# A change to a kernel

A Trainium2 kernel in raw Bass. Each change is traced through the code before it is run; then its result is given, and at the end why.

## The inputs

From the reference program:

~~~python
D_MODEL = 1024
BATCH = 1
SEQ = 512
DEPTH = 2
MLA_HEADS = 8
MLA_NOPE = 64
MLA_ROPE = 32
MLA_V = 64
MLA_Q_RANK = 768
MLA_KV_RANK = 256
DSA_HEADS = 4
DSA_DIM = 64
IDX_HEADS = 8
IDX_DIM = 32
DSA_TOPK_MAX = 256
RET_HEADS = 4
RET_DK = 64
RET_DV = 64
RET_CHUNK = 128
D_FF = 4 * D_MODEL
ROPE_THETA = 10000.0
EPS = 1e-6
Q_BLOCK = 128
MIX_WIDTH = MLA_HEADS * MLA_V + DSA_HEADS * DSA_DIM + RET_HEADS * RET_DV
MLA_COLS = (MLA_Q_RANK, MLA_KV_RANK, MLA_ROPE)
DSA_COLS = (DSA_HEADS * DSA_DIM, DSA_DIM, DSA_DIM, IDX_HEADS * IDX_DIM, IDX_DIM, IDX_HEADS)
RET_COLS = (RET_HEADS * RET_DK, RET_HEADS * RET_DK, RET_HEADS * RET_DV, RET_HEADS * RET_DV)
SPLITS = MLA_COLS + DSA_COLS + RET_COLS
IN_WIDTH = sum(SPLITS)
HEAD_DIM = 64
N_GDN = 6
N_NSA = 6
N_NSA_KV = 2
NSA_REP = N_NSA // N_NSA_KV
N_SB = 4
D_GDN = N_GDN * HEAD_DIM
D_NSA = N_NSA * HEAD_DIM
D_NSA_KV = N_NSA_KV * HEAD_DIM
D_SB = N_SB * HEAD_DIM
D_MIX = D_GDN + D_NSA + D_SB
GDN_CONV = 4
GDN_CHUNK = 64
def setup_inputs(seed=0):
    out = dict(first_inputs(seed))
    for name, value in second_inputs(seed + 1).items():
        if name != "x":
            out[name + "_2"] = value
    return out
def setup_inputs(seed=0):
    import zlib
    import numpy as np
    out = dict(_drawn_inputs(seed))
    spreads = {}
    factors = {'g_q': 6.91,
     'ln_mix_2': 4.99,
     'gdn_norm_2': 25.567,
     'nsa_pe_k_2': 8.0,
     'nsa_norm_2': 64.0,
     'sb_norm_2': 64.0,
     'ln_ffn_2': 7.472,
     'ln_ple_2': 64.0,
     'ple_norm_2': 185.747,
     'ln_final_2': 169.628,
     'nsa_pe_v_2': 8.0}
    for name, (base, spread) in spreads.items():
        noise = np.random.default_rng([zlib.crc32(name.encode()), seed]).standard_normal(out[name].shape)
        drawn = base * np.exp(spread * noise) if base else spread * noise
        out[name] = jnp.asarray(drawn.astype(out[name].dtype))
    for name, factor in factors.items():
        out[name] = (out[name] * factor).astype(out[name].dtype)
    return out
~~~

## The kernel

This version passes the check below. Parts that the changes do not touch are left out, as marked.

~~~python
import math
from contextlib import ExitStack, contextmanager
import numpy as np
import concourse.bass as bass
from concourse import mybir
from concourse.alu_op_type import AluOpType as ALU
F32 = mybir.dt.float32
F32R = mybir.dt.float32r
I32 = mybir.dt.int32
ACT = mybir.ActivationFunctionType
AX = mybir.AxisListType
P = 128
SEQ = 512
TT = SEQ // P
# ... lines 15 to 42 left out
HD = 64
GDN_H, NSA_H, NSA_G, SB_H = 6, 6, 2, 4
# ... lines 45 to 48 left out
N_CMP = (SEQ - CMP_LEN) // CMP_STRIDE + 1
# ... lines 50 to 72 left out
    tiles = rows // P
# ... lines 74 to 99 left out
        self.engine, self.sem, self.count = engine, sem, 0
# ... lines 101 to 108 left out
        self.ps = ctx.enter_context(nc.psum_tensor("ps", [P, 8, BANK], F32))
# ... lines 110 to 118 left out
    def tile(self, name, shape, dt=F32, **where):
        return self.nc.sbuf_tensor(name + self.tag, shape, dt, **where)
# ... lines 121 to 147 left out
        at = {}
# ... lines 149 to 171 left out
class SplitWeights:
    def __init__(self, core, ctx, name, n_chunks, hi_made, lo_made, gain=None, buf=None):
# ... lines 174 to 176 left out
        self.tiles = [0]
# ... lines 178 to 186 left out
    def make_hi(self, act, j):
# ... lines 188 to 192 left out
        src, g, row = self.c.chunk(self.first + j), self.gain.get(j), self.plan[j][0]
        for k in range(self.plan[j][1]):
            if g is None:
                self.c.nc.scalar.copy(self.part(j, 0, k), src[:, k, :]).then_inc(self.hi_made, 1)
# ... lines 197 to 202 left out
        src, g, row = self.c.chunk(self.first + j), self.gain.get(j), self.plan[j][0]
# ... lines 204 to 220 left out
    nc.tensor.matmul(bank, sh, mh, start=start, stop=False)
    nc.tensor.matmul(bank, sh, ml, start=False, stop=False)
    return nc.tensor.matmul(bank, sl, mh, start=False, stop=stop)
def norm_transpose(c, name, src, groups, gain, half, hl, load=None):
    nc = c.nc
    G = len(groups)
# ... lines 227 to 282 left out
def gemm_tokens(c, name, aT, k_tiles, n_chunks, out, add=None, k0=0):
    nc = c.nc
    deep = [q[1][1] for q in c.queue[c.used:]]
    cols, at = [], 0
# ... lines 287 to 295 left out
    with ExitStack() as ctx, c.stage(name, "hi", "lo", "filled", "act_kept", "dve_kept") as (
# ... lines 297 to 324 left out
        def keep(engine, n, scalar):
            _, _, n0, width = w.plan[cols[n][0]]
            for t in range(TT):
# ... lines 328 to 334 left out
                if scalar:
                    nc.scalar.copy(out(t, n0, width), bank).then_inc(act_kept, 1)
# ... lines 337 to 370 left out
def transpose_tiles(c, name, jobs, also_pool=None, also_act=None, first_dve=None, wait_source=None, by_dve=None,
# ... lines 372 to 378 left out
    def halves(i, dst):
# ... lines 380 to 383 left out
    with c.stage(name, "turned", "act_kept", "dve_kept", "made", "acted", goes_on=goes_on) as (
# ... lines 385 to 389 left out
        def kept(engine, i):
            if i in by_dve:
                engine.wait_ge(dve_kept, by_dve.index(i) + 1)
            else:
                engine.wait_ge(act_kept, by_act.index(i) + 1)
# ... lines 395 to 433 left out
        def _(dve):
            if first_dve is not None:
                first_dve(dve, made)
            for i, (src, m, dst, scale) in enumerate(jobs):
                if i in split:
                    dve.wait_ge(act_kept, by_act.index(i) + 1)
# ... lines 440 to 449 left out
def transpose_split(c, name, src, hl, n):
    nc = c.nc
    with c.stage(name, "turned", "his") as (block, turned, his):
# ... lines 453 to 459 left out
        def _(act):
            for k in range(n):
                act.wait_ge(turned, k + 1)
                nc.scalar.copy(hl[:, 0, k, :], c.banks(k)).then_inc(his, 1)
# ... lines 464 to 468 left out
def relu_squared_gemm(c, name, hl, F, u):
    nc = c.nc
    per_chunk, deep = 4, DM // P // 4
    with ExitStack() as ctx:
        r = ctx.enter_context(c.tile(name + "r", [P, 4, SEQ], F32))
        y = ctx.enter_context(c.tile(name + "y", [P, 4, SEQ], F32))
        with c.stage(name, "hi", "lo", "filled", "relu_done", "squared", "his", "los") as (
# ... lines 476 to 501 left out
            def _(act):
                made = 0
                for g in range(F // per_chunk):
# ... lines 505 to 507 left out
                    for b in range(per_chunk):
# ... lines 509 to 516 left out
                        if f:
                            act.wait_ge(squared, f)
                            nc.scalar.copy(u[:, 0, f - 1, :], y[:, (f - 1) % 4, :]).then_inc(his, 1)
                act.wait_ge(squared, F)
                nc.scalar.copy(u[:, 0, F - 1, :], y[:, (F - 1) % 4, :]).then_inc(his, 1)
# ... lines 522 to 543 left out
class TokenSplit:
    def __init__(self, c, hl, src, turned, his, los):
        self.c, self.hl, self.src = c, hl, src
# ... lines 547 to 554 left out
        bank = self.c.banks(2 * t + b).rearrange("p (k n) -> p k n", n=P)
        part = lambda half: self.hl[:, half, 4 * b:4 * b + 4, t * P:(t + 1) * P]
        return bank, part(0), part(1)
    def high(self, act, t):
        for b in range(2):
            bank, hi, _ = self.views(t, b)
            act.wait_ge(self.turned, 2 * t + b + 1)
            self.c.nc.scalar.copy(hi, bank).then_inc(self.his, 1)
# ... lines 563 to 577 left out
        self.ssq, self.rstd, self.junk, self.xn, self.half = scaled or (None,) * 5
    def piece(self, pe, n, j, t):
        w, c = self.w, self.c
        row, kt, _, width = w.plan[j]
# ... lines 582 to 722 left out
        for i, (half, t) in enumerate(pairs_of_tiles(0, 1)):
# ... lines 724 to 733 left out
    def __init__(self, c, ssq, rstd, half, junk, sems, order=(0, 1, 2, 3)):
        self.c, self.ssq, self.rstd, self.half, self.junk, self.order = c, ssq, rstd, half, junk, order
# ... lines 736 to 757 left out
class Projection:
    def __init__(self, c, w, cols, aT, out, sems, free, ready, rstd=None, bank=None, act_tiles=(0, 2)):
        self.c, self.w, self.cols, self.aT, self.out, self.rstd = c, w, cols, aT, out, rstd
        self.bank = bank or (lambda n, t: (n % 2) * TT + t)
# ... lines 762 to 767 left out
        row, kt, _, width = w.plan[j]
# ... lines 769 to 784 left out
    def wait_kept(self, pe, n, t):
        if t in self.act_tiles:
            pe.wait_ge(self.act_kept, len(self.act_tiles) * n + self.act_tiles.index(t) + 1)
        else:
            pe.wait_ge(self.dve_kept, len(self.dve_tiles) * n + self.dve_tiles.index(t) + 1)
# ... lines 790 to 833 left out
class IndexSearch:
# ... lines 835 to 840 left out
    def tile(self, t):
        return self.score[:, SCORE_AT[t]:SCORE_AT[t] + (t + 1) * P]
# ... lines 843 to 845 left out
        both = self.rows[:, :, 0:I_WI].rearrange("p t (h d) -> p t h d", d=IDX_D)
# ... lines 847 to 860 left out
    def keep_queries(self, act, banks):
        act.wait_ge(self.turned, 1)
        self.c.nc.scalar.copy(self.qiT[:, 0, :], self.c.banks(banks[0]))
        self.c.nc.scalar.copy(self.qiT[:, 1, :], self.c.banks(banks[1])).then_inc(self.act_kept, 1)
# ... lines 865 to 1200 left out
class DeltaGates:
    def __init__(self, c, zab, rows, half, qkv, g, a, e, ea, norm, sq, sems):
        self.c, self.zab, self.rows, self.half, self.qkv, self.g = c, zab, rows, half, qkv, g
# ... lines 1204 to 1206 left out
        W = GDN_H * HD
# ... lines 1208 to 1269 left out
    def total(self, dve, t):
        dve.wait_ge(self.squared, t + 1)
        self.c.nc.vector.tensor_reduce(self.norm[:, t, :], self.sq[:, t % 2, :].rearrange("p (h d) -> p h d", d=HD),
                                       AX.X, ALU.add).then_inc(self.summed, 1)
# ... lines 1274 to 1280 left out
    def scale(self, dve):
        nc, H = self.c.nc, GDN_H
# ... lines 1283 to 1288 left out
        nc.vector.tensor_tensor(self.q4, self.q4, wide(self.norm[:, :, 0:H]), ALU.mult).then_inc(self.normed, 1)
        nc.vector.tensor_tensor(self.k4, self.k4, wide(self.norm[:, :, H:]), ALU.mult).then_inc(self.normed, 1)
        nc.vector.tensor_tensor(self.v4, self.v4, wide(self.g["beta"]), ALU.mult).then_inc(self.normed, 1)
def projections_b(c, hl, cols, rows, half, proj, zab, qkv, g, sT, scratch, cos, sin, pos_i, small_loads, end):
# ... lines 1293 to 1302 left out
    with ExitStack() as ctx:
# ... lines 1304 to 1309 left out
        with c.stage("bin", "hi", "lo", "final_meaned", "final_rooted", "final_rows",
# ... lines 1311 to 1401 left out
            def keep_turned_act(act, f):
                act.wait_ge(c_turned, f + 1)
                nc.scalar.copy(*turned_view(f)).then_inc(c_act, 1)
# ... lines 1405 to 1697 left out
class ReluSquared:
# ... lines 1699 to 1723 left out
    def high(self, act, f):
        act.wait_ge(self.squared, self.base + f + 1)
        self.c.nc.scalar.copy(self.u[:, 0, f, :], self.y[:, f % 4, :]).then_inc(self.his, 1)
# ... lines 1727 to 1842 left out
class ConvGate:
# ... lines 1844 to 1880 left out
        cw, a, bank = self.weight(f), self.acc[:, (self.all + f) % 4, :], self.c.banks(f % 8)
# ... lines 1882 to 1902 left out
    def high(self, act, m):
        act.wait_ge(self.timed, self.base + m + 1)
        self.c.nc.scalar.copy(self.u[:, 0, m, :], self.silus[:, m, :]).then_inc(self.his, 1)
# ... lines 1906 to 1935 left out
class LayerTail:
# ... lines 1937 to 1940 left out
        self.ssq, self.rstd, self.junk, self.half, self.row, self.row_dram = ssq, rstd, junk, half, row, row_dram
# ... lines 1942 to 1951 left out
    def high_p(self, act):
        for k in range(2):
            act.wait_ge(self.p_turned, k + 1)
            self.c.nc.scalar.copy(self.pT[:, 0, k, :], self.c.banks(k)).then_inc(self.p_his, 1)
# ... lines 1956 to 1977 left out
        row, kt = w.plan[j][0:2]
# ... lines 1979 to 2090 left out
def out_and_conv_feed_forward(c, mix, hl, cols, rows, half, p_dram, u, acc, silus, ple, pT, ple_row,
# ... lines 2092 to 2095 left out
    with ExitStack() as ctx:
# ... lines 2097 to 2104 left out
        with c.stage("bff", "hi", "lo", "mix_turned", "mix_his", "mix_los", "out_filled", "out_added", "squares",
# ... lines 2106 to 2198 left out
            def _(dve):
# ... lines 2200 to 2207 left out
                for n, parts in enumerate(down[1].parts):
# ... lines 2209 to 2217 left out
def rope(eng, step, x, cos, sin, tmp, heads, half):
    shape = [P, TT, heads, half]
    x1, x2 = x[:, :, :, 0:half], x[:, :, :, half:2 * half]
    cb = cos.unsqueeze(2).broadcast_to(shape)
    sb = sin.unsqueeze(2).broadcast_to(shape)
# ... lines 2223 to 2252 left out
        self.outs_kept, self.q_his, self.q_los, self.sums, self.gated = sems
# ... lines 2254 to 2267 left out
def softmax_attention(c, name, heads, meanwhile=None, beside=None, ready=None, guest=None,
# ... lines 2269 to 2272 left out
    with ExitStack() as ctx:
# ... lines 2274 to 2281 left out
        with c.stage(name, "scores", "maxed", "probs", "turned", "probsT", "outs", "kept", "step", "pool_step",
# ... lines 2283 to 2289 left out
            def _(pe):
                for i in range(U + 4):
                    if i < U:
# ... lines 2293 to 2303 left out
                        for n, (q, k) in enumerate(pairs):
# ... lines 2305 to 2311 left out
                    if 0 <= u < U:
# ... lines 2313 to 2315 left out
                        elif guest is not None:
                            guest.wait_turn(pe)
                        elif front is not None:
                            front.wait_turn(pe, u)
                        for j in range(units[u][1] + 1):
                            ins = nc.tensor.transpose(c.ps[:, 4 + u % 2, j * P:(j + 1) * P],
                                                      p[:, u % 3, j * P:(j + 1) * P], c.ident)
                        ins.then_inc(turned, 1)
                    u = i - 4
                    if 0 <= u < U:
# ... lines 2326 to 2329 left out
                        elif u % TT == 0 and front is not None:
# ... lines 2331 to 2340 left out
            def _(dve):
                step = Steps(dve, step_sem)
                for i in range(U + 5):
                    if i < U:
# ... lines 2345 to 2350 left out
                        nc.vector.tensor_reduce(negmax[:, i % 8:i % 8 + 1], c.ps[:, i % NS, 0:nk],
                                                AX.X, ALU.max, negate=True).then_inc(maxed, 1)
# ... lines 2353 to 2357 left out
                    if 0 <= u < U and u % TT == TT - 1:
                        h = units[u][0]
                        head, w = heads[h], weight[:, h % 2, :]
                        wide = w.unsqueeze(2).broadcast_to([P, TT, HD])
# ... lines 2362 to 2371 left out
            def _(act):
                for i in range(U + 3):
# ... lines 2374 to 2387 left out
                    if 0 <= u < U:
# ... lines 2389 to 2392 left out
                        nc.scalar.copy(pT[:, u % 2, 0:nk], c.ps[:, 4 + u % 2, 0:nk]).then_inc(probsT, 1)
def retention(c, name, qT, kT, v, decay, out, gate, g_ret, var, beside, queries,
# ... lines 2395 to 2397 left out
    with c.stage(name, "dots", "inners", "outs", "kept", "step", "squares", "q_his", "q_los", "sums", "gated",
# ... lines 2399 to 2401 left out
        def _(pe):
            def dot_pairs(k):
# ... lines 2404 to 2409 left out
                for b in range(2):
                    r = slice(HD * b, HD * (b + 1))
# ... lines 2412 to 2414 left out
            def out_of(h):
# ... lines 2416 to 2418 left out
                elif h == 0:
# ... lines 2420 to 2435 left out
        def _(dve):
# ... lines 2437 to 2448 left out
            for h in range(RET_H):
                dve.wait_ge(squares, h + 1)
                nc.vector.tensor_reduce(var[:, :, h], sq[:, h], AX.X, ALU.add).then_inc(sums, 1)
# ... lines 2452 to 2459 left out
        def _(act):
# ... lines 2461 to 2466 left out
            for h in range(RET_H):
# ... lines 2468 to 2470 left out
                nc.scalar.copy(out[:, :, h, :], o).then_inc(kept, 1)
    return kept, q_his, q_los, sums, gated
def group_norm(nc, pool, step, out, gate, sums, half):
    shape = [P, TT, RET_H, HD]
    wide = lambda r: r.unsqueeze(3).broadcast_to(shape)
    step(nc.gpsimd.tensor_scalar(sums, sums, 1.0 / HD, EPS, ALU.mult, ALU.add))
    step(nc.gpsimd.tensor_tensor(sums, sums, half[:, 0:1].unsqueeze(2).broadcast_to([P, TT, RET_H]), ALU.pow))
    step(nc.gpsimd.tensor_tensor(out, out, wide(sums), ALU.mult))
    step(nc.gpsimd.tensor_tensor(out, out, gate, ALU.mult))
def head_norm(c, name, src, heads, gain, dst, half, center=False, gate=None, scratch=None):
    nc = c.nc
    shape = [P, TT, heads, HD]
    with ExitStack() as ctx:
# ... lines 2484 to 2486 left out
        with c.stage(name, "summed", "power", "rstd", "step") as (
                block, summed, power, rstd, step_sem):
            @block.gpsimd
            def _(pool):
# ... lines 2491 to 2493 left out
                nc.gpsimd.tensor_tensor(
                    ssq, ssq, half[:, 0:1].unsqueeze(2).broadcast_to([P, TT, heads]),
                    ALU.pow).then_inc(rstd, 1)
            @block.vector
            def _(dve):
                step = Steps(dve, step_sem)
                z = src
                if center:
                    step(nc.vector.tensor_reduce(mean[:], src, AX.X, ALU.add))
                    step(nc.vector.tensor_scalar(mean[:], mean[:], -1.0 / HD, None, ALU.mult))
                    step(nc.vector.tensor_tensor(y, src, mean[:].unsqueeze(3).broadcast_to(shape), ALU.add))
                    z = y
                step(nc.vector.tensor_tensor(sq, z, z, ALU.mult))
                nc.vector.tensor_reduce(ssq, sq, AX.X, ALU.add).then_inc(summed, 1)
# ... lines 2508 to 2514 left out
                nc.vector.tensor_tensor(dst, sq, ssq.unsqueeze(3).broadcast_to(shape), ALU.mult)
class RotationTables:
# ... lines 2517 to 2522 left out
    def vector(self, dve):
# ... lines 2524 to 2536 left out
        step(nc.vector.tensor_tensor(ang[:], pos[:].unsqueeze(2).broadcast_to(shape),
                                     self.inv.unsqueeze(1).broadcast_to(shape), ALU.mult))
# ... lines 2539 to 2553 left out
def conv_gemm(c, name, hl, widths, taps, weight, acc, silu_out, times=None):
# ... lines 2555 to 2558 left out
    blocks = sum(sizes)
    F, u = times or (blocks, None)
    with ExitStack() as ctx, c.stage(name, "hi", "lo", "filled", "convolved", "silus", "step", "timed",
# ... lines 2562 to 2568 left out
        def _(pe):
            for g, size in enumerate(sizes):
                if starts[g] + size > 8:
                    pe.wait_ge(convolved, starts[g] + size - 8)
                for j in range(g * deep, (g + 1) * deep):
                    row, kt = w.plan[j][0:2]
                    for b in range(size):
                        for k in range(kt):
                            if b == 0:
                                w.wait_tile(pe, j, k)
                            s = slice(b * P, (b + 1) * P)
# ... lines 2580 to 2585 left out
                        elif row + kt == 8:
                            ins.then_inc(filled, 1)
        @block.vector
        def _(dve):
# ... lines 2590 to 2595 left out
            for g, size in enumerate(sizes):
# ... lines 2597 to 2619 left out
            for m in range(max(0, blocks - F - 2), blocks - F):
                low(m)
        @block.scalar
        def _(act):
            def high(m):
                if m >= 0:
                    act.wait_ge(timed, m + 1)
                    nc.scalar.copy(u[:, 0, m, :], silu_out(m)).then_inc(his, 1)
            made = 0
            for g, size in enumerate(sizes):
# ... lines 2630 to 2638 left out
            if F < blocks:
                high(blocks - F - 1)
        if F < blocks:
            @block.gpsimd
            def _(pool):
                pool.wait_ge(silus, F)
                for f in range(F, blocks):
# ... lines 2646 to 2691 left out
class HeadNorm:
    def __init__(self, nc, src, gain, half, sq, ssq, sems):
        self.nc, self.src, self.gain, self.half, self.sq, self.ssq = nc, src, gain, half, sq, ssq
# ... lines 2695 to 2698 left out
    def total(self, dve):
        dve.wait_ge(self.squared, 1)
        self.nc.vector.tensor_reduce(self.ssq, self.sq, AX.X, ALU.add).then_inc(self.summed, 1)
    def weigh(self, dve, t):
        dve.wait_ge(self.summed, 1)
        self.nc.vector.tensor_tensor(self.src[:, t], self.src[:, t], self.gain.broadcast_to([P] + self.shape[2:]),
                                     ALU.mult).then_inc(self.squared, 1)
    def root(self, pool):
        pool.wait_ge(self.summed, 1)
        self.nc.gpsimd.tensor_scalar(self.ssq, self.ssq, 1.0 / HD, EPS, ALU.mult, ALU.add).then_inc(self.powered, 1)
        pool.wait_ge(self.powered, 1)
        self.nc.gpsimd.tensor_tensor(self.ssq, self.ssq, self.half[:, 0:1].unsqueeze(2).broadcast_to(self.shape[0:3]),
                                     ALU.pow).then_inc(self.powered, 1)
    def scale(self, dve):
        dve.wait_ge(self.powered, 2)
        dve.wait_ge(self.squared, 1 + TT)
        self.nc.vector.tensor_tensor(self.src, self.src, self.ssq.unsqueeze(3).broadcast_to(self.shape), ALU.mult)
def delta_inverse(c, name, g, kT, kbT, qT, LT, attnT, dec, X, XT, whole, Y, M, norm_of, z4, z_gain, fade_keys):
    nc = c.nc
    H = GDN_H
    sizes = [2, 4, 8, 16, 32, 64]
    units = [(s, h) for s in sizes for h in range(H)]
    U, both = len(units), len(units) - H
    sl = [slice(t * P, (t + 1) * P) for t in range(TT)]
    four = lambda m: m.unsqueeze(1).broadcast_to([P, TT, P])
    by4 = lambda a: a.rearrange("p (t n) -> p t n", t=TT)
    W = TT * HD
    low, high = slice(0, HD), slice(HD, P)
# ... lines 2727 to 2732 stand in the diff
                 "powered") as (
            block, rows, row_masked, decays, dots, decayed, LT_made, cleared, cut, started, turned, X_kept, Ys, Y_kept,
            Zs, masked, XT_grown, M_turned, X_grown, *norm_sems):
        norm = norm_of(norm_sems)
# ... lines 2737 to 2745 stand in the diff
                if h >= 2:
                    pe.wait_ge(X_kept, h - 1)
                turn(6 + h % 2, XT[:, h, :]).then_inc(turned, 1)
            for h in range(H):
                b, pair = HD * (h % 2), h // 2
                if h >= 2:
                    pe.wait_ge(decays, h - 1)
                for t in range(TT):
                    ins = nc.tensor.matmul(c.ps[:, h % 2, sl[t]], g["gcum"][:, t, h:h + 1].broadcast_to([P, P]),
                                           c.ident, start=True, stop=True)
                ins.then_inc(rows, 1)
                if h >= 2:
                    pe.wait_ge(LT_made, h - 1)
                for bank, rhs in ((2, kbT), (4, qT)):
                    for t in range(TT):
                        ins = nc.tensor.matmul(c.ps[:, bank + h % 2, sl[t]], kT[b:b + HD, pair, sl[t]],
                                               rhs[b:b + HD, pair, sl[t]], start=True, stop=True)
                ins.then_inc(dots, 1)
                if h >= 3:
                    turn_start(h - 3)
            for h in range(H - 3, H):
                turn_start(h)
            for i in range(U + 4):
                if i < U:
                    s, h = units[i]
                    if i < H:
                        pe.wait_ge(X_kept, i + 1)
                    else:
                        pe.wait_ge(X_grown, i - H + 1)
                    if i >= 2:
                        pe.wait_ge(Y_kept, i - 1)
# ... lines 2777 to 2790 stand in the diff
                    s, h = units[u]
                    pe.wait_ge(Y_kept, u + 1)
                    if u >= 2:
# ... lines 2794 to 2807 stand in the diff
                    pe.wait_ge(masked, m + 1)
                    if m >= 2:
                        pe.wait_ge(X_grown, m - 1)
                    turn(4 + m % 2, M[:, m % 8, :]).then_inc(M_turned, 1)
        @block.scalar
        def _(act):
            def keep_start(h):
                act.wait_ge(turned, h + 1)
                nc.scalar.copy(X[:, h, :], c.ps[:, 6 + h % 2, 0:W]).then_inc(X_kept, 1)
            for h in range(H):
                act.wait_ge(row_masked, h + 1)
                if h >= 2:
                    act.wait_ge(decayed, h - 1)
                for t in range(TT):
                    ins = nc.scalar.activation(dec[:, h % 2, sl[t]], c.ps[:, h % 2, sl[t]], ACT.Exp,
                                               bias=g["minus_g"][:, t, h:h + 1])
                ins.then_inc(decays, 1)
                if h >= 3:
                    keep_start(h - 3)
            for h in range(H - 3, H):
                keep_start(h)
            for i, (s, h) in enumerate(units):
# ... lines 2830 to 2841 stand in the diff
                dve.wait_ge(rows, h + 1)
                r = by4(c.banks(h % 2))
                nc.vector.tensor_tensor(r, r, four(c.cst("inclT")), ALU.add).then_inc(row_masked, 1)
            mask_rows(0)
            for h in range(H):
                if h + 1 < H:
                    mask_rows(h + 1)
                dve.wait_ge(decays, h + 1)
                dve.wait_ge(dots, h + 1)
                d = dec[:, h % 2, :]
# ... lines 2852 to 2860 stand in the diff
                    s, h = units[i]
                    dve.wait_ge(Zs, i + 1)
                    if s == HD:
                        nc.vector.tensor_scalar(whole4[low, h, :, high], by4(c.ps[low, 2 + i % 2, 0:W]), -1.0, None,
                                                ALU.mult).then_inc(masked, 1)
                    else:
                        if i >= 8:
                            dve.wait_ge(XT_grown, i - 7)
                            dve.wait_ge(M_turned, i - 7)
                        nc.vector.tensor_tensor(by4(M[:, i % 8, :]), by4(c.ps[:, 2 + i % 2, 0:W]),
                                                c.cst(f"high{s}").unsqueeze(1).broadcast_to([P, TT, HD]), ALU.mult
                                                ).then_inc(masked, 1)
                m = i - 2
                if 0 <= m < both:
                    h = units[m][1]
                    dve.wait_ge(M_turned, m + 1)
                    if m < H:
                        dve.wait_ge(X_kept, m + 1)
                    else:
                        dve.wait_ge(X_grown, m - H + 1)
                    nc.vector.tensor_tensor(X[:, h, :], X[:, h, :], c.ps[:, 4 + m % 2, 0:W], ALU.add
                                            ).then_inc(X_grown, 1)
                if i == 6:
                    norm.square(dve)
                if i == 9:
                    norm.total(dve)
                if 11 <= i < 11 + TT:
                    norm.weigh(dve, i - 11)
                if i == 18:
                    norm.scale(dve)
        @block.gpsimd
        def _(pool):
            nc.gpsimd.memset(whole4[high, :, :, low], 0.0).then_inc(cleared, 1)
            pool.wait_ge(cleared, 1)
            for i in range(TT):
                fade_keys(pool, i)
            for h in range(H):
                xt = by4(XT[:, h, :])
                pool.wait_ge(cut, h + 1)
                nc.gpsimd.tensor_tensor(xt, xt, c.cst("ident64").unsqueeze(1).broadcast_to([P, TT, HD]), ALU.add
# ... lines 2901 to 2903 left out
            for i, (s, h) in enumerate(units):
                if i == 14:
                    norm.root(pool)
                if 20 <= i < 20 + TT:
                    t = i - 20
                    nc.gpsimd.tensor_tensor(z4[:, t], z4[:, t], z_gain.broadcast_to([P, H, HD]), ALU.mult)
                if s == HD:
                    continue
                pool.wait_ge(masked, i + 1)
                if i >= H:
                    pool.wait_ge(XT_grown, i - H + 1)
                else:
                    pool.wait_ge(started, i + 1)
                nc.gpsimd.tensor_tensor(XT[:, h, :], XT[:, h, :], M[:, i % 8, :], ALU.add).then_inc(XT_grown, 1)
def delta_scan(c, name, g, XT, attnT, qeT, vb, minus_wT, vn, out, z4, half):
    nc = c.nc
    H = GDN_H
    A = H // 2
    sl = [slice(t * P, (t + 1) * P) for t in range(TT)]
    own = lambda h: slice(h * HD, (h + 1) * HD)
    two = lambda pair: slice(pair * P, (pair + 1) * P)
    halves = [(slice(b * HD, (b + 1) * HD), b) for b in range(2)]
    with ExitStack() as ctx:
        sb = lambda n, s: ctx.enter_context(c.tile(name + n, s, F32))
        S, faded = sb("S", [P, 2, A, P]), sb("faded", [P, A, HD])
        sq, ssq = sb("sq", [P, 2, H, HD]), sb("ssq", [P, TT, H])
        with c.stage(name, "ws", "ws_kept", "news", "news_kept", "outs", "outs_kept", "grown", "states", "cleared",
# ... lines 2931 to 2934 left out
            def _(pe):
                for pair in range(A):
                    for h in (2 * pair, 2 * pair + 1):
                        b = HD * (h % 2)
                        for t in range(TT):
                            ins = nc.tensor.matmul(c.ps[b:b + HD, pair, sl[t]], g["kbe"][:, t, own(h)],
                                                   XT[:, h, sl[t]], start=True, stop=True)
                    ins.then_inc(ws, 1)
                for t in range(TT):
# ... lines 2944 to 2948 left out
                    for pair in range(A):
# ... lines 2950 to 2952 left out
                        for h in (2 * pair, 2 * pair + 1):
                            ins = nc.tensor.matmul(c.ps[:, new, own(h)], XT[:, h, sl[t]], vb[:, t, own(h)],
# ... lines 2955 to 2959 left out
                    if t < TT - 1:
                        for h in range(H):
# ... lines 2962 to 2976 left out
            def _(act):
# ... lines 2978 to 2980 left out
                for t in range(TT):
                    o = c.ps[:, (4, 7)[t % 2], 0:H * HD].rearrange("p (h d) -> p h d", d=HD)
# ... lines 2983 to 2986 left out
                    nc.scalar.copy(out[:, t], o).then_inc(outs_kept, 1)
            def wide(t):
                return ssq[:, t, :].unsqueeze(2).broadcast_to([P, H, HD])
            @block.gpsimd
            def _(pool):
                nc.gpsimd.memset(S[:], 0.0).then_inc(cleared, 1)
                for t in range(TT):
# ... lines 2994 to 2997 left out
                    nc.gpsimd.tensor_tensor(ssq[:, t, :], ssq[:, t, :], half[:, 0:H], ALU.pow).then_inc(powered, 1)
# ... lines 2999 to 3005 left out
            def _(dve):
                by_pair = g["etot"].rearrange("p t (a b) -> p t a b", b=2)
                def total(t):
                    dve.wait_ge(squared, t + 1)
                    nc.vector.tensor_reduce(ssq[:, t, :], sq[:, t % 2], AX.X, ALU.add).then_inc(summed, 1)
                dve.wait_ge(cleared, 1)
                for t in range(TT):
# ... lines 3013 to 3015 left out
                    nc.vector.tensor_copy(vn[:, t % 2, :], c.ps[:, (3, 6)[t % 2], 0:H * HD]).then_inc(news_kept, 1)
# ... lines 3017 to 3027 left out
                    if t >= 1:
                        for r, b in halves:
                            ins = nc.vector.tensor_tensor(
                                faded[r], S[r, t % 2, :, r], by_pair[r, t, :, b].unsqueeze(2).broadcast_to([HD, A, HD]),
# ... lines 3032 to 3037 left out
                    for r, b in halves:
# ... lines 3039 to 3045 left out
class CompressedTail:
# ... lines 3047 to 3049 left out
    def __init__(self, c, tiles, work, queries, gates, out, score_at, sems, wait_kept):
# ... lines 3051 to 3053 left out
        (self.scores, self.step_sem, self.centred, self.exps, self.masked, self.p_turned, self.p_kept, self.outs,
# ... lines 3055 to 3071 left out
    def tensor(self, pe, i):
        c, nc = self.c, self.c.nc
        for a, at in enumerate(self.turned_at):
            if i == at:
                pe.wait_ge(self.masked, 1)
                if a:
                    pe.wait_ge(self.outs_kept, a)
                for t in range(TT):
                    ins = nc.tensor.transpose(c.ps[0:2 * NW, self.BANK, t * P:(t + 1) * P],
                                              self.s[:, a, t].rearrange("p b n -> p (b n)"), c.ident)
# ... lines 3082 to 3090 left out
    def scalar(self, act, i):
        nc = self.c.nc
        if i in self.HIGH_AT:
            self.queries.high(act, 2 + self.HIGH_AT.index(i)).then_inc(self.q_his, 1)
# ... lines 3095 to 3097 left out
        for a, at in enumerate(self.turned_at):
            if i == at:
                act.wait_ge(self.p_turned, a + 1)
                nc.scalar.copy(self.pT[:, a, :], self.c.ps[0:2 * NW, self.BANK, :]).then_inc(self.p_kept, 1)
# ... lines 3102 to 3104 left out
    def by_tile(self, m):
        return m.rearrange("p (t n) -> p t n", n=N_CMP).unsqueeze(2).broadcast_to([P, TT, 2, N_CMP])
    def vector(self, dve, i):
# ... lines 3108 to 3113 left out
        if i in self.LOW_AT:
            self.query_low(dve, 2 + self.LOW_AT.index(i))
        if i == self.ADD_AT:
            dve.wait_ge(self.scores, 1)
            dve.wait_ge(self.padded, 3)
            for a in range(NSA_H // 2):
                bank, at = self.score_at(a)
                ins = nc.vector.tensor_tensor(
                    self.s[:, a, :, :, 0:N_CMP], c.ps[:, bank, at:at + TT * 2 * NW].rearrange(
                        "p (t b n) -> p t b n", t=TT, b=2)[:, :, :, 0:N_CMP], self.by_tile(c.cst("cmp_neg")), ALU.add)
            step(ins)
        if i == self.LEAST_AT:
            step(nc.vector.tensor_reduce(self.each, self.flat, AX.X, ALU.max))
            nc.vector.tensor_tensor(self.flat, self.flat, self.each.unsqueeze(2).broadcast_to(wide),
                                    ALU.subtract).then_inc(self.centred, 1)
        if i == self.SEEN_AT:
            dve.wait_ge(self.exps, 1)
            for a in range(NSA_H // 2):
                ins = nc.vector.tensor_tensor(self.s[:, a, :, :, 0:N_CMP], self.s[:, a, :, :, 0:N_CMP],
                                              self.by_tile(c.cst("cmp_seen")), ALU.mult)
            ins.then_inc(self.masked, 1)
        if i == self.SUM_AT:
            dve.wait_ge(self.masked, 1)
            step(nc.vector.tensor_reduce(self.each, self.flat, AX.X, ALU.add))
# ... lines 3138 to 3142 left out
        for a, at in enumerate(self.turned_at):
            if i == at + 3:
                dve.wait_ge(self.outs, a + 1)
                nc.vector.tensor_tensor(self.out[:, :, 2 * a:2 * a + 2, :], c.banks(self.BANK).rearrange(
                    "p (t b d) -> p t b d", t=TT, b=2), self.st[:, a].unsqueeze(3).broadcast_to([P, TT, 2, HD]),
                                        ALU.mult).then_inc(self.outs_kept, 1)
                dve.wait_ge(self.outs_kept, a + 1)
def turned_and_compressed(c, name, turns, pads, w2, pe_tiles, kv2T, qT, queries, gates, out, mask_product, ctx):
# ... lines 3151 to 3154 left out
    H, G, N = NSA_H, NSA_G, N_CMP
# ... lines 3156 to 3159 left out
    A = H // 2
# ... lines 3161 to 3168 left out
    with c.stage(name, "turned", "act_kept", "dve_kept", "pe_here", "biased", "silus", "small", "small_kept",
                 "scores", "step", "centred", "exps", "masked", "p_turned", "p_kept", "outs", "outs_kept", "padded", "q_his", "q_los",
                 goes_on=True) as (
            block, turned, act_kept, dve_kept, pe_here, biased, silus, small, small_kept, scores, step_sem, centred,
            exps, masked, p_turned, p_kept, outs, outs_kept, padded, q_his, q_los):
        def wait_kept(engine, i):
            if i in by_dve:
                engine.wait_ge(dve_kept, by_dve.index(i) + 1)
            else:
                engine.wait_ge(act_kept, by_act.index(i) + 1)
        work = kv2T[:].rearrange("p i g n -> p (i g n)")
        tail = CompressedTail(c, (s[:], st[:], pT, vc),
# ... lines 3181 to 3183 left out
                              (scores, step_sem, centred, exps, masked, p_turned, p_kept, outs, outs_kept, padded,
                               q_his, q_los, pe_here, small_kept), wait_kept)
        def own_half(f):
            return slice(HD * (f % 2), HD * (f % 2 + 1))
        def halves(i):
# ... lines 3189 to 3194 left out
        def _(pool):
            for at, pad in enumerate([kc[:], vc[:], s[:]] + pads):
# ... lines 3197 to 3203 left out
        def _(pe):
            def turn(i):
# ... lines 3206 to 3208 left out
                for t in range(TT):
                    part, twice = src(t)
                    dst = c.ps[:, i % 4, t * P:(t + 1) * P]
                    if twice:
                        for r in (0, HD):
                            ins = nc.tensor.matmul(dst[r:r + HD], part, c.ident, start=True, stop=True)
                    else:
                        ins = nc.tensor.transpose(dst, part, c.ident)
# ... lines 3217 to 3261 left out
        def _(act):
            def keep(i):
                act.wait_ge(turned, i + 1)
                if i in split:
                    ins = nc.scalar.copy(turns[i][1].hi, c.ps[:, i % 4, :])
                else:
                    for dst, src in halves(i):
# ... lines 3269 to 3272 left out
            def silu(i):
                act.wait_ge(c.chunk_used, first + i + 1)
                nc.scalar.copy(bias[:, i:i + 1], hid_ps[i][:, 0, NB - 1:NB]).then_inc(biased, 1)
# ... lines 3276 to 3294 left out
        def _(dve):
            def keep(i):
                dve.wait_ge(turned, i + 1)
                if i in split:
                    dve.wait_ge(act_kept, by_act.index(i) + 1)
# ... lines 3300 to 3304 left out
                else:
                    for dst, src in halves(i):
# ... lines 3307 to 3313 left out
            for a, b in zip(mask_product, (c.ident, c.causal)):
# ... lines 3315 to 3318 left out
            def spread(dst, src):
                for at, group in dst:
                    n = at.shape[1]
                    ins = nc.vector.tensor_copy(at, src[:, group].unsqueeze(1).broadcast_to(
# ... lines 3323 to 3327 left out
            for b in range(2):
                r, ones = slice(HD * b, HD * (b + 1)), group_of(b).index(1)
# ... lines 3330 to 3336 left out
            for b in range(2):
                r, ones = slice(NW * b, NW * b + N), group_of(b).index(1)
# ... lines 3339 to 3346 left out
def stick_breaking(c, name, qT, kT, v, out, other):
# ... lines 3348 to 3350 left out
    with ExitStack() as ctx:
# ... lines 3352 to 3356 left out
        xo, gain, half = other
# ... lines 3358 to 3360 left out
        with c.stage(name, "squared", "summed", "powered", "hidden", "dots", "masked", "act_step", "logs", "softs", "suffix", "sums", "joined", "weights",
                     "outs", "kept") as (block, squared, summed, powered, hidden, dots, masked, act_step, logs, softs, suffix, sums, joined,
                                         weights, outs, kept):
            @block.tensor
            def _(pe):
                for i in range(U + 8):
                    if i < U:
                        h, j = units[i]
                        b, pair = HD * (h % 2), h // 2
                        if i >= 4:
                            pe.wait_ge(masked, i - 3)
# ... lines 3372 to 3376 left out
                    if 0 <= u < U:
# ... lines 3378 to 3382 left out
                        ins = nc.tensor.matmul(bank, c.cst("minus_from"), sp_[:, h % 2, j, 0:SEQ - j * P],
# ... lines 3384 to 3412 left out
            def _(act):
                nc.scalar.preload_act_table_set("natural_log_exp_and_others")
                for i in range(U + 3):
                    if i < U:
# ... lines 3417 to 3419 left out
                        act.wait_ge(masked, i + 1)
# ... lines 3421 to 3436 left out
            def _(dve):
                nc.vector.tensor_copy(hide[:, 0:P], c.cst("strictT")).then_inc(hidden, 1)
                nc.vector.memset(hide[:, P:], 0.0).then_inc(hidden, 1)
                dve.wait_ge(hidden, 2)
                for i in range(U + 3):
                    if i < U:
# ... lines 3443 to 3446 left out
                        nc.vector.tensor_tensor(z[:, i % 3, 0:w], c.ps[:, i % 4, 0:w], hide[:, 0:w],
                                                ALU.add).then_inc(masked, 1)
# ... lines 3449 to 3467 left out
                    if 4 <= i < 4 + TT:
                        t = i - 4
                        dve.wait_ge(squared, t + 1)
                        nc.vector.tensor_reduce(ssq[:, t], sq[:, t], AX.X, ALU.add).then_inc(summed, 1)
# ... lines 3472 to 3536 left out
        same = here // (2 * s) == there // (2 * s)
# ... lines 3538 to 3546 left out
        where, at = {}, 0
# ... lines 3548 to 3552 left out
def first_block(c, d, cst, layers=DEPTH):
# ... lines 3554 to 3558 left out
    half = cst("half")
# ... lines 3560 to 3578 left out
def first_layer(c, gains, g_ret, tables, decay, half, first_loads, late_load, last):
# ... lines 3580 to 3585 left out
    with ExitStack() as ctx2:
# ... lines 3587 to 3592 left out
        with ExitStack() as ctx3:
# ... lines 3594 to 3614 left out
            def centre_values(dve, done, i):
                rv = heads(A_RV, RET_H, RET_D)
                if i == 8:
                    nc.vector.tensor_reduce(vsum[:], rv, AX.X, ALU.add).then_inc(done, 1)
# ... lines 3619 to 3690 left out
    at, where = 0, {}
# ... lines 3692 to 3699 left out
def second_block(c, d, cst, pos_i, layers=DEPTH):
    c.cst, c.tag = cst, ""
    half = cst("half")
# ... lines 3703 to 3805 left out
def gated_delta(c, mix, zab, qkv, g, rows, half):
    nc = c.nc
    W = GDN_H * HD
# ... lines 3809 to 3811 left out
    with ExitStack() as ctx:
# ... lines 3813 to 3821 left out
        for src, dst in ((qkv[:, :, W:2 * W], kT), (qkv[:, :, 0:W], qT), (g["kb"], kbT), (g["qe"], qeT)):
# ... lines 3823 to 3837 left out
        LT, attnT, XT = (work[:, 6 * i:6 * i + 6, :] for i in (0, 1, 3))
# ... lines 3839 to 3844 left out
        with ExitStack() as ctx1:
            sb1 = lambda n, s: ctx1.enter_context(c.tile("b_" + n, s, F32))
            sq, ssq = sb1("sbsq", [P, TT, SB_H, HD])[:], sb1("sbssq", [P, TT, SB_H])[:]
            delta_inverse(c, "dinv", g, kT, kbT, qT, LT, attnT, dec, half_X, half_XT, XT,
                          packed(hT[:, 0:2, :], 4), packed(hT[:, 2:6, :], 8),
                          lambda sems: HeadNorm(nc, out_s, rows["sb_norm"].unsqueeze(1), half, sq, ssq, sems), z4,
# ... lines 3851 to 3853 left out
def program(nc, d, out):
# ... lines 3855 to 3857 left out
    with ctx:
        c = Core(nc, ctx)
        pos = c.sb("pos_i", [P, TT], I32)
        for which, where in (("a", where_a), ("b", where_b)):
            with nc.sbuf_tensor("const_" + which, [P, width(where)], F32) as ct:
                cst = lambda n, ct=ct, where=where: ct[:, where[n][0]:where[n][1]]
# ... lines 3864 to 3938 left out
~~~

## The check

Each version is built for the chip and then run in the instruction-level simulator with its race detector on. The run must end, and the outputs must be finite and agree with the reference within bounds. A version can fail by a data race, a semaphore race, a deadlock, NaN or inf, wrong values, a read of memory that it has not written, or a refusal by the build. The simulator fills memory that was never written with NaN and refuses most reads of bytes that still belong to an earlier tile.

## Change 1, to the kernel above

~~~diff
--- before.py
+++ after.py
@@ -2727,6 +2727,9 @@
     halves = (low, high)
     ps = lambda bank, t, r: c.ps[r, bank, t * HD:(t + 1) * HD]
     tile = lambda a, t, r: a[r, t * HD:(t + 1) * HD]
+    swapped = lambda t, r: (2 * (t // 2) + halves.index(r), halves[t % 2])
+    blocks = [(t + b, halves[(b + d) % 2]) for t in range(0, TT, 2) for d in range(2) for b in range(2)]
+    two_by_two = lambda a: a.rearrange("p (t b n) -> p t b n", b=2, n=HD)
     LT4, whole4 = (a.rearrange("p h (t n) -> p h t n", t=TT) for a in (LT, whole))
     with c.stage(name, "rows", "row_masked", "decays", "dots", "decayed", "LT_made", "cleared", "cut", "started", "turned",
                  "X_kept", "Ys", "Y_kept", "Zs", "masked", "XT_grown", "M_turned", "X_grown", "squared", "summed",
@@ -2737,9 +2740,8 @@
         @block.tensor
         def _(pe):
             def turn(bank, src):
-                for t in range(TT):
-                    for r in halves:
-                        ins = nc.tensor.matmul(ps(bank, t, r), tile(src, t, r), c.ident[r, r], start=True, stop=True)
+                for a in range(0, W, P):
+                    ins = nc.tensor.transpose(c.ps[:, bank, a:a + P], src[:, a:a + P], c.ident)
                 return ins
             def turn_start(h):
                 pe.wait_ge(started, h + 1)
@@ -2777,14 +2779,13 @@
                     else:
                         pe.wait_ge(decays, H)
                         pe.wait_ge(LT_made, H)
-                    for t in range(TT):
+                    for t, r in blocks:
                         if s < HD:
-                            for r in halves:
-                                ins = nc.tensor.matmul(ps(i % 2, t, r), LT4[r, h, t, r], tile(X[:, h, :], t, r),
-                                                       start=True, stop=True)
-                        else:
-                            ins = nc.tensor.matmul(ps(i % 2, t, high), LT4[low, h, t, high], tile(X[:, h, :], t, low),
-                                                   start=True, stop=True)
+                            ins = nc.tensor.matmul(ps(i % 2, *swapped(t, r)), LT4[r, h, t, r],
+                                                   tile(X[:, h, :], t, r), start=True, stop=True)
+                        elif r == low:
+                            ins = nc.tensor.matmul(ps(i % 2, *swapped(t, high)), LT4[low, h, t, high],
+                                                   tile(X[:, h, :], t, low), start=True, stop=True)
                     ins.then_inc(Ys, 1)
                 u = i - 2
                 if 0 <= u < U:
@@ -2794,14 +2795,14 @@
                         pe.wait_ge(masked, u - 1)
                     if u >= H:
                         pe.wait_ge(XT_grown, u - H + 1)
-                    for t in range(TT):
+                    for t, r in blocks:
+                        at = swapped(t, r)
                         if s < HD:
-                            for r in halves:
-                                ins = nc.tensor.matmul(ps(2 + u % 2, t, r), tile(Y[:, u % 4, :], t, r),
-                                                       tile(XT[:, h, :], t, r), start=True, stop=True)
-                        else:
-                            ins = nc.tensor.matmul(ps(2 + u % 2, t, low), tile(Y[:, u % 4, :], t, high),
-                                                   tile(XT[:, h, :], t, high), start=True, stop=True)
+                            ins = nc.tensor.matmul(ps(2 + u % 2, *at), tile(Y[:, u % 4, :], *at),
+                                                   tile(XT[:, h, :], *at), start=True, stop=True)
+                        elif r == high:
+                            ins = nc.tensor.matmul(ps(2 + u % 2, t, low), tile(Y[:, u % 4, :], *at),
+                                                   tile(XT[:, h, :], *at), start=True, stop=True)
                     ins.then_inc(Zs, 1)
                 m = i - 4
                 if 0 <= m < both:
@@ -2830,12 +2831,15 @@
                 act.wait_ge(Ys, i + 1)
                 if i >= 4:
                     act.wait_ge(Zs, i - 3)
-                r = slice(0, P) if s < HD else high
-                nc.scalar.copy(Y[r, i % 4, :], c.ps[r, i % 2, 0:W]).then_inc(Y_kept, 1)
-                if s == HD:
+                if s < HD:
+                    nc.scalar.copy(Y[:, i % 4, :], c.ps[:, i % 2, 0:W]).then_inc(Y_kept, 1)
+                else:
+                    nc.scalar.copy(two_by_two(Y[:, i % 4, :])[:, :, 1, :], two_by_two(c.ps[:, i % 2, 0:W])[:, :, 1, :]
+                                   ).then_inc(Y_kept, 1)
                     act.wait_ge(XT_grown, i - H + 1)
-                    for r in halves:
-                        nc.scalar.copy(whole4[r, h, :, r], by4(XT[r, h, :]))
+                    for b, r in enumerate(halves):
+                        for a, half in enumerate(halves):
+                            nc.scalar.copy(whole4[r, h, a::2, r], two_by_two(XT[half, h, :])[:, :, b, :])
         @block.vector
         def _(dve):
             def mask_rows(h):
@@ -2852,9 +2856,11 @@
                 nc.vector.tensor_tensor(LT[:, h, :], c.banks(2 + h % 2), d, ALU.mult).then_inc(decayed, 1)
                 nc.vector.tensor_tensor(attnT[:, h, :], c.banks(4 + h % 2), d, ALU.mult).then_inc(LT_made, 1)
                 dve.wait_ge(LT_made, h + 1)
-                for r in halves:
-                    ins = nc.vector.tensor_tensor(by4(XT[r, h, :]), LT4[r, h, :, r],
-                                                  c.cst("high1")[r].unsqueeze(1).broadcast_to([HD, TT, HD]), ALU.mult)
+                for b, r in enumerate(halves):
+                    for a, half in enumerate(halves):
+                        ins = nc.vector.tensor_tensor(
+                            two_by_two(XT[half, h, :])[:, :, b, :], LT4[r, h, a::2, r],
+                            c.cst("high1")[r].unsqueeze(1).broadcast_to([HD, TT // 2, HD]), ALU.mult)
                 ins.then_inc(cut, 1)
             for i in range(U + 2):
                 if i < U:
~~~

### Trace

1. Hunks in order.
 - Hunk 1 adds `swapped`, `blocks` and `two_by_two`.
 - Hunk 2: `turn` becomes two 128-column transposes per head instead of eight 64x64 matmuls. It touches PSUM banks 6/7 and 4/5.
 - Hunk 3: the Y products (banks 0/1) go to swapped positions.
 - Hunk 4: the Z products (banks 2/3) read Y and XT at swapped positions. For `s == HD` they write `(t, low)`.
 - Hunk 5: ACT keeps Y with a new view for `s == HD`, and moves XT into `whole4` with four copies instead of two.
 - Hunk 6: DVE makes the first XT with four multiplies instead of two, shape [64, 2, 64].
 - No semaphore is added or removed.

2. Helpers.
 - `swapped(0, low)` = (0, low) and `swapped(0, high)` = (1, low).
 - `swapped(1, low)` = (0, high) and `swapped(1, high)` = (1, high). `swapped(2, high)` = (3, low).
 - Applied twice it returns its argument, so it is a permutation of the eight blocks.
 - `blocks` for t=0 gives (0,low), (1,high), (0,high), (1,low); for t=2 it gives (2,low), (3,high), (2,high), (3,low). All eight appear once.
 - `halves` is defined just above. The loop name `half` shadows no parameter of `delta_inverse`.

3. Does the first XT land in the swapped layout?
 - With r = halves[b] and `a::2`, the source is LT block (2g+a, b).
 - The destination is `two_by_two(XT[half, h, :])[:, :, b, :]`: rows half a, chunk 2g+b, which is `swapped(2g+a, r)`.
 - Shapes are [64, 2, 64] on all three operands. Both SBUF inputs start on `r`, so they share a quadrant. The VectorE rule on two SBUF inputs is met, and the output may start elsewhere, as the printed `whole4[low, h, :, high]` write from banks on `low` does for columns only.
 - Is an output on other partitions legal here? The VectorE section of the Trainium skill judges input and output start quadrants separately and only delays the instruction. Partition starts are 0 and 64, with 64 rows each. No printed rule refuses it.
 - The four writes cover all 128 rows by 256 columns, so the pool's `ident64` add meets no unwritten byte. Only the fourth write raises `cut`; the DVE queue is strict FIFO, and the two-write form signalled in the same way.

4. Does `turn` carry swapped XT to natural X?
 - For a=0, source rows b and chunk b' go to output rows b' and chunk b.
 - The XT block stored at (1, low), natural (0, high), goes to (0, high). For a=128 the same holds with chunks 2 and 3.
 - X is therefore natural, with each block transposed. Output columns are 0..255 of one bank, which is what `keep_start` reads as `0:W`.
 - Each transpose is fp32 into fp32 PSUM with the [128,128] identity. It starts its own group and nothing accumulates afterwards. `ins` is the last of two in-order PE instructions.
 - The sources are fully written: XT by step 3 and the ident add before `started`, M by the full-partition DVE multiply before `masked`.

5. Y for s=2, h=0, i=0.
 - Block (0, high) is `LT4[high, 0, 0, high]` against `X[high, chunk 0]`, both on partitions 64..127. The output is bank 0, rows 0..63, chunk 1.
 - Stationary and moving operands share partitions for every block, and the output width is 64. All eight positions are filled once, so `copy(Y[:, i % 4, :], c.ps[:, i % 2, 0:W])` reads only written words. Y is swapped.
 - Bank reuse: at i=2 the PE waits for `Y_kept` >= 1, which frees bank 0. Slot 0 of Y at i=4 waits for `Zs` >= 1. Both waits still cover the complete footprint.

6. Z for s<HD, u=0.
 - Output `ps(2, *at)` is Y(at) transposed times XT(at), with both operands and the output on the same half. Natural Y and natural XT of the same (t, r) meet at `at`, so Z is swapped.
 - `M` takes Z with `high{s}` broadcast over the four chunks. XT and M then add in the same layout, and `turn(4 + m % 2, M…)` brings M back to natural for `X += …`.
 - Is the mask the same in both partition halves? Its construction is left out. A natural-layout block in either half needed the same 64x64 mask, because each 64-row chunk is the same problem. The name `ident64`, spread over both halves, fits that reading.

7. Last round, s=64, i=30..35.
 - Y: `elif r == low` gives four matmuls, `LT4[low, h, t, high]` by X(t, low), into `swapped(t, high)` = (1,low), (1,high), (3,low), (3,high).
 - ACT copies chunk index 1 of each pair on all 128 rows: exactly those four blocks. Even chunks are neither copied nor read.
 - Z: `elif r == high` reads Y and XT at (1,low) for t=0, (1,high) for t=1, (3,low) for t=2 and (3,high) for t=3. It writes `(t, low)`. DVE reads `c.ps[low, 2 + i % 2, 0:W]`, four chunks, all written.
 - `ins` is set in both branches before `then_inc`.

8. Copy to `whole4`.
 - `whole4[r, h, a::2, r]` takes rows half a, chunk 2g+b: natural (2g+a, r). The diagonal blocks are complete.
 - The wait `XT_grown >= i - H + 1`, e.g. 25 at i=30, is the last growth of head 0. It still precedes all four copies, and no later XT write exists. ACT moves data between partition halves from one start to another at 0 or 64.
 - The DVE write at (low, high) and the pool zero at (high, low) touch other bytes.

9. Row tiles and PSUM.
 - Y at i=0: block (0,low) uses array rows 0..63 and writes bank 0, partitions 0..63. Block (0,high) uses rows 64..127 and writes the same bank and quadrants, other columns.
 - The final Z is closer: (1,high) then (0,high) go back to back from array rows 64..127 and 0..63 into partitions 0..63 of one bank, with no wait.
 - The old code wrote each quadrant from one row tile only within a unit. The Trainium skill's PSUM page says two such TensorE writes in flight together raise a collision on silicon, so this is a genuine hazard.
 - Does the check see it? That page also states that matmuls start and complete in program order, and the byte ranges are disjoint. A race detector that orders one queue's instructions finds nothing. Whether this simulator models row-tile overlap is not shown. This one stays open.

10. Waits and rounding.
 - The X reads in Y still follow `X_kept` or `X_grown`. XT reads in Z still follow `XT_grown >= u - H + 1`, and for u<H the Y data derives from X, which came after `started`.
 - The XT write by the pool against the PE's Z read of the same unit is ordered by `masked`, which follows `Zs`. `turn_start` reads XT before X exists, so before any growth.
 - Transposing by identity is a pure move, so values do not drift.

11. Weighing. Layout, coverage and waits agree in every traced unit. The riskiest new access is the final Z into `ps(2 + u % 2, t, low)` from both row halves. For its values it is closed by `whole4[low, h, :, high]` reading `c.ps[low, …]` after `Zs`; its row-tile overlap is the remaining risk, as a bank conflict. The forecast is a pass, with the data-race letter second.

Verdict before the run: it passes the check (chance of passing: 72 in 100).

### Result

The version failed with a data race.

~~~text
PsumBankConflict: PSUM bank conflict (core 0): PE WRITE(ps) and the earlier PE WRITE(ps) both use PSUM bank 0, partitions 0-31, and nothing orders them: the earlier instruction is PE instruction #8093 and engine PE is only synchronized with PE instructions through #8088. PSUM collision: two Tensor Engine matmuls from different row tiles (stationary operands at SBUF partitions 0 and 64, tiling mode 64x64) write the same PSUM bank quadrant (partitions 0-63 and 0-63) without ordering. The PE array runs different row tiles of one tiling mode concurrently; on trn2 this is NRT error 1004 (PSUM_COLLISION) at 4 or more fp32 columns per matmul and silently wrong sums at 1-2 columns.
Prior Instruction I-17433 :  PE Matmult wait:S[dinv23_LT_made]>=6 out=[dt.float32@ps_set:[[4096, 64], [1, 64]]] in=[dt.float32@b_work_0_set+6144:[[12288, 64], [1, 64]], dt.float32@b_work_0_set:[[12288, 64], [1, 64]]] start_tensor_calc=True stop_tensor_calc=True tile_size=(64, 64) tile_position=(0, 0) 
Current Instruction I-17435 :  PE Matmult out=[dt.float32@ps_set+64:[[4096, 64], [1, 64]]] in=[dt.float32@b_work_0_set+792576:[[12288, 64], [1, 64]], dt.float32@b_work_0_set+786496:[[12288, 64], [1, 64]]] start_tensor_calc=True stop_tensor_calc=True tile_size=(64, 64) tile_position=(64, 0) 
~~~

## Trying a fix

Step 9 found it: PE I-17433 (row tile 0) and I-17435 (row tile 64) write bank 0, partitions 0-63, unordered. Row tiles need separate banks: 6/7 hold high-row Y products and odd-`t` final Z products, the same slip, once `X_kept` frees those banks.

~~~diff
--- before.py
+++ after.py
@@ -2772,5 +2772,5 @@
                     s, h = units[i]
                     if i < H:
-                        pe.wait_ge(X_kept, i + 1)
+                        pe.wait_ge(X_kept, min(i + 5, H))
                     else:
                         pe.wait_ge(X_grown, i - H + 1)
@@ -2782,5 +2782,5 @@
                     for t, r in blocks:
                         if s < HD:
-                            ins = nc.tensor.matmul(ps(i % 2, *swapped(t, r)), LT4[r, h, t, r],
+                            ins = nc.tensor.matmul(ps(i % 2 + 6 * halves.index(r), *swapped(t, r)), LT4[r, h, t, r],
                                                    tile(X[:, h, :], t, r), start=True, stop=True)
                         elif r == low:
@@ -2802,5 +2802,5 @@
                                                    tile(XT[:, h, :], *at), start=True, stop=True)
                         elif r == high:
-                            ins = nc.tensor.matmul(ps(2 + u % 2, t, low), tile(Y[:, u % 4, :], *at),
+                            ins = nc.tensor.matmul(ps(2 + u % 2 + 4 * (t % 2), t, low), tile(Y[:, u % 4, :], *at),
                                                    tile(XT[:, h, :], *at), start=True, stop=True)
                     ins.then_inc(Zs, 1)
@@ -2833,5 +2833,8 @@
                     act.wait_ge(Zs, i - 3)
                 if s < HD:
-                    nc.scalar.copy(Y[:, i % 4, :], c.ps[:, i % 2, 0:W]).then_inc(Y_kept, 1)
+                    for b in range(2):
+                        ins = nc.scalar.copy(two_by_two(Y[:, i % 4, :])[:, :, b, :],
+                                             two_by_two(c.ps[:, i % 2 + 6 * b, 0:W])[:, :, b, :])
+                    ins.then_inc(Y_kept, 1)
                 else:
                     nc.scalar.copy(two_by_two(Y[:, i % 4, :])[:, :, 1, :], two_by_two(c.ps[:, i % 2, 0:W])[:, :, 1, :]
@@ -2868,6 +2871,9 @@
                     dve.wait_ge(Zs, i + 1)
                     if s == HD:
-                        nc.vector.tensor_scalar(whole4[low, h, :, high], by4(c.ps[low, 2 + i % 2, 0:W]), -1.0, None,
-                                                ALU.mult).then_inc(masked, 1)
+                        for a in range(2):
+                            ins = nc.vector.tensor_scalar(whole4[low, h, a::2, high],
+                                                          two_by_two(c.ps[low, 2 + i % 2 + 4 * a, 0:W])[:, :, a, :],
+                                                          -1.0, None, ALU.mult)
+                        ins.then_inc(masked, 1)
                     else:
                         if i >= 8:
~~~

Low-row Y products fill even chunks of banks 0/1, high-row products odd chunks of 6/7; final Z splits by `t % 2`. `min(i + 5, H)` covers the last start transposes, and `Y_kept` and `masked` cover later reuse. Each semaphore still rises once per unit. No second bank use of 6/7 shows in the stage. A fault hidden by the first, likely in the cross-half copies or left-out masks, is the main risk; a pass is likelier. Chance of passing: 85 in 100.

The patched version passed the check.

The run confirms that the patched version passes; it was not run on a chip. The patch cures the fault and keeps the transposes. It gives up the single Y copy and single final multiply, and the first five Y units wait for a higher count of `X_kept`, that is, for later heads. The forecast's "No second bank use of 6/7" is false: the start transposes, Y and final Z all use them, ordered by `X_kept` and then by `Y_kept`. Its "Low-row Y products fill even chunks" holds only for `s < HD`: at `s == HD` they fill the odd chunks of banks 0/1. "Row tiles need separate banks" is too strict, since separate quadrants or a wait also keep them apart. For final Z, output at `*at` would put each row tile on its own quadrants, if the DVE read each half there. The final-Z edits were not tested alone.

## Why change 1 failed

The deciding rule is in the message and in the PSUM page of the Trainium skill: two TensorE writes from different row tiles of one tiling mode into one bank × quadrant, with nothing ordering them, collide, even at disjoint columns. Before the change, `ps(i % 2, t, r)` kept each half of the array on its own quadrants. A chip would be harmed: that page measured error 1004 at 4 or more fp32 columns per matmul, and these have 64.

The trace in hindsight. Step 9 went wrong. It quoted the collision rule and then decided "A race detector that orders one queue's instructions finds nothing" from program order and disjoint bytes. Neither removes a row-tile collision, because the rule goes by bank × quadrant and row tiles run concurrently. Whether the check models it was left open, and the forecast took the side of a pass. Listing row tile, bank and output half for the first three Y matmuls shows the collision from the printed code.

Step 5 had the same pair and tested operand partitions, coverage and bank reuse, but not row tiles. Step 9 is right that the final Z pair goes back to back, while the Y pair has one matmul between. Step 11 then named only the final Z as the riskiest access, yet Y at i=0 has the same fault and is issued first.

The final-Z fault was real in the code, with operands at (1, low) and (1, high) both writing partitions 0-63, though no run stopped at it. The patched version lacks it, because even and odd `t` write different banks there.

To carry over. When a change moves the operands or outputs of matmuls that use only part of the array's rows, tabulate stationary start partition, bank and output quadrant for all matmuls that no wait keeps apart, not only for neighbours. Two different row tiles of one tiling mode in one bank × quadrant with nothing ordering them fail, even at disjoint columns and in program order on one queue.
